# A change to a kernel

A Trainium2 kernel in Tile for eight cores. Each change is traced through the code before it is run; then its result is given, and at the end why.

## The inputs

From the reference program:

~~~python
D_MODEL = 1024
BATCH = 1
SEQ = 2048
DEPTH = 1
GRID_W = 64
N_HEADS = 8
N_KV_HEADS = 2
HEAD_DIM = 64
GQA_GROUP = N_HEADS // N_KV_HEADS
ATTN_WIDTH = N_HEADS * HEAD_DIM
KV_WIDTH = N_KV_HEADS * HEAD_DIM
LRU_WIDTH = D_MODEL - ATTN_WIDTH
LRU_BLOCKS = 8
LRU_BLOCK = LRU_WIDTH // LRU_BLOCKS
LRU_C = 8.0
LRU_CONV_W = 4
D_FF = 3 * D_MODEL
FFN_CONV_W = 3
Q_BLOCK = 128
ROPE_THETA = 10000.0
EPS = 1e-6
IN_WIDTH = ATTN_WIDTH + 2 * KV_WIDTH + 2 * LRU_WIDTH
kernel_name = "hymba_attn_rglru_convffn_encoder"
_drawn_inputs = setup_float32
def setup_float32(seed: int = 0) -> dict:
    key = jax.random.key(0)
    ks = jax.random.split(key, 32)
    f32 = jnp.float32
    def nrm(k, shape, scale):
        return jax.random.normal(k, shape, f32) * scale
    def gain(k, shape):
        return 1.0 + 0.02 * jax.random.normal(k, shape, f32)
    def lam_init(k):
        u = jax.random.uniform(k, (DEPTH, LRU_WIDTH), f32, 0.9, 0.999)
        a = u ** (1.0 / LRU_C)
        return jnp.log(a) - jnp.log1p(-a)
    L = DEPTH
    return {
        "x": jax.random.normal(ks[0], (BATCH, SEQ, D_MODEL), f32),
        "norm1_g": gain(ks[1], (L, D_MODEL)),
        "w_in": nrm(ks[2], (L, D_MODEL, IN_WIDTH), D_MODEL ** -0.5),
        "q_norm_g": gain(ks[3], (L, HEAD_DIM)),
        "k_norm_g": gain(ks[4], (L, HEAD_DIM)),
        "lru_conv_w": nrm(ks[5], (L, LRU_CONV_W, LRU_WIDTH), LRU_CONV_W ** -0.5),
        "lru_conv_b": nrm(ks[6], (L, LRU_WIDTH), 0.01),
        "wa_f": nrm(ks[7], (L, LRU_BLOCKS, LRU_BLOCK, LRU_BLOCK), LRU_BLOCK ** -0.5),
        "ba_f": nrm(ks[8], (L, LRU_BLOCKS, LRU_BLOCK), 0.01),
        "wx_f": nrm(ks[9], (L, LRU_BLOCKS, LRU_BLOCK, LRU_BLOCK), LRU_BLOCK ** -0.5),
        "bx_f": nrm(ks[10], (L, LRU_BLOCKS, LRU_BLOCK), 0.01),
        "lam_f": lam_init(ks[11]),
        "wa_b": nrm(ks[12], (L, LRU_BLOCKS, LRU_BLOCK, LRU_BLOCK), LRU_BLOCK ** -0.5),
        "ba_b": nrm(ks[13], (L, LRU_BLOCKS, LRU_BLOCK), 0.01),
        "wx_b": nrm(ks[14], (L, LRU_BLOCKS, LRU_BLOCK, LRU_BLOCK), LRU_BLOCK ** -0.5),
        "bx_b": nrm(ks[15], (L, LRU_BLOCKS, LRU_BLOCK), 0.01),
        "lam_b": lam_init(ks[16]),
        "w_out": nrm(ks[17], (L, D_MODEL, D_MODEL), D_MODEL ** -0.5),
        "norm2_g": gain(ks[18], (L, D_MODEL)),
        "w_up": nrm(ks[19], (L, D_MODEL, 2 * D_FF), D_MODEL ** -0.5),
        "up_conv_w": nrm(ks[20], (L, FFN_CONV_W, 2 * D_FF), FFN_CONV_W ** -0.5),
        "up_conv_b": nrm(ks[21], (L, 2 * D_FF), 0.01),
        "w_down": nrm(ks[22], (L, D_FF, D_MODEL), D_FF ** -0.5),
        "final_g": gain(ks[23], (D_MODEL,)),
    }
def setup_float32(seed=0):
    import zlib
    import numpy as np
    out = dict(_drawn_inputs(seed))
    spreads = {}
    factors = {'norm1_g': 4.126,
     'q_norm_g': 8.0,
     'k_norm_g': 8.0,
     'ba_f': 43.027,
     'bx_f': 40.27,
     'ba_b': 47.772,
     'bx_b': 43.629,
     'norm2_g': 11.763,
     'up_conv_b': 22.38,
     'final_g': 8.447}
    for name, (base, spread) in spreads.items():
        noise = np.random.default_rng([zlib.crc32(name.encode()), seed]).standard_normal(out[name].shape)
        drawn = base * np.exp(spread * noise) if base else spread * noise
        out[name] = __import__('jax').numpy.asarray(drawn.astype(out[name].dtype))
    for name, factor in factors.items():
        out[name] = (out[name] * factor).astype(out[name].dtype)
    return out
def setup_inputs():
    return {k: jnp.asarray(v).astype(jnp.bfloat16) for k, v in setup_float32(0).items()}
~~~

## The kernel

This version passes the check below. Parts that the changes do not touch are left out, as marked.

~~~python
import numpy as np
import concourse.bass as bass
import concourse.tile as tile
from concourse import mybir
from concourse.libnrt import PhysicalAddress, logical_to_physical_core_id
from concourse.masks import make_identity
from concourse.replica_groups import get_dma_mask_from_physical
F32, BF = mybir.dt.float32, mybir.dt.bfloat16
ACT = mybir.ActivationFunctionType
ALU = mybir.AluOpType
AX = mybir.AxisListType
EPS = 1e-6
GROUPS = [list(range(8))]
def input_shard_spec():
    eight = ("core_a", "core_b", "hbm")
    spec = {"lru_conv_w": (None, None, eight), "lru_conv_b": (None, eight)}
    for s in "fb":
        for n in ("wa_", "wx_"):
            spec[n + s] = (None, eight, None, None)
        for n in ("ba_", "bx_"):
            spec[n + s] = (None, eight, None)
        spec["lam_" + s] = (None, eight)
    return spec
def _rope_tables():
# ... lines 25 to 27 left out
    for half, pos in enumerate((t // 64, t % 64)):
        ang = pos.astype(np.float32)[:, None] * inv[None, :].astype(np.float32)
        o = half * 32
        cos[:, o:o + 16] = cos[:, o + 16:o + 32] = np.cos(ang)
        sin[:, o:o + 16], sin[:, o + 16:o + 32] = -np.sin(ang), np.sin(ang)
    return np.concatenate([cos, sin], axis=1)
# ... lines 34 to 45 left out
def _engine_masks(peers):
    for per in (4, 2, 1):
        free, got = 0xFFFF, {}
        for p in sorted(peers, key=lambda p: bin(p.mask).count("1")):
            m = 0
            for e in range(16):
                if (free & p.mask) >> e & 1 and bin(m).count("1") < per:
# ... lines 53 to 55 left out
        if all(bin(m).count("1") == per for m in got.values()):
            return got, per
    raise AssertionError("no engines")
def _exchange(tc, cc, sem, group_of, src_of, dst_of, acquire):
    for arm in tc.SwitchCoreId([mybir.EngineType.Pool], n=256):
        me = arm.logical % 8
        ranks = group_of(me)
        peers = [_Peer(arm, r) for r in ranks]
        masks, per = _engine_masks(peers)
        cc.remote_dma_fused([
            bass.RemoteDMATransfer(
                dma_engine_mask=masks[p.rank],
                pieces=[([src], [bass.Dst(dst, rid=p.rid, pnc=p.pnc, write_sem=sem.sem)])
                        for src, dst in zip(src_of(k), dst_of(ranks.index(me)))])
            for k, p in enumerate(peers)])
        cc.wait_inc(sem, per * len(ranks), acquire=acquire)
def _gather_to_0(tc, cc, sem, src, dst_of, acquire):
    for arm in tc.SwitchCoreId([mybir.EngineType.Pool], n=256):
        me = arm.logical % 8
        p = _Peer(arm, 0)
        cc.remote_dma_fused([bass.RemoteDMATransfer(
            dma_engine_mask=p.mask, srcs=[src],
            dsts=[bass.Dst(dst_of(me), rid=p.rid, pnc=p.pnc, write_sem=sem.sem)])])
        if me == 0:
# ... lines 80 to 84 left out
            cc.wait_inc(sem, n, acquire=acquire)
def kernel(tc, ins, outs):
# ... lines 87 to 92 left out
    x2d, w_in2, w_out2 = ins["x"][0], ins["w_in"][0], ins["w_out"][0]
    w_up2, w_down2 = ins["w_up"][0], ins["w_down"][0]
    from contextlib import ExitStack
    with ExitStack() as st:
        const = st.enter_context(tc.tile_pool(name="const", bufs=1))
        wts = st.enter_context(tc.tile_pool(name="wts", bufs=1))
# ... lines 99 to 101 left out
        exq = pst.enter_context(tc.tile_pool(name="exq", bufs=3, space=P))
        smp = pst.enter_context(tc.tile_pool(name="smp", bufs=1, space=P))
        smt = smp.tile([128, 4, 128], F32, name="smt")
        sm_next = [0]
        def mx():
            return mxp.tile([128, 1024], F32, name="mx")
        def ex(dt=F32):
            return exq.tile([128, 512 if dt == F32 else 1024], dt, name="ex")
        def sm(shape):
            i = sm_next[0] % 4
            sm_next[0] += 1
            return smt[0:shape[0], i, 0:shape[1]]
        w_out_sb = wts.tile([128, 8, 1024], BF, name="w_out_sb")
        xres = wts.tile([128, 2, 1024], BF, name="xres")
        xhrow = wts.tile([32, 128], BF, name="xhrow")
        fgb = wts.tile([128, 1024], BF, name="fgb")
        mixT = wts.tile([128, 2050], BF, name="mixT")
        rcv2 = [wts.tile([128, 8, 130], BF, name=f"rcv2_{h}") for h in range(2)]
        w_up_sb, w_dn = [], []
        def chunk(j):
            pool = st.enter_context(tc.tile_pool(name=f"chunk{j}", bufs=1, reuse_waits="tile"))
            w_up_sb.append(pool.tile([128, 2, 8, 768], BF, name=f"w_up{j}"))
            w_dn.append(pool.tile([128, 6, 1024], BF, name=f"w_dn{j}"))
        def load_chunk(j):
            for e in range(2):
                c0 = j * 768 + e * 3072
                nc.sync.dma_start(out=w_up_sb[j][:, e], in_=w_up2[:, c0:c0 + 768].rearrange("(k p) c -> p k c", p=128))
            nc.sync.dma_start(out=w_dn[j][:], in_=w_down2[j * 768:j * 768 + 768].rearrange("(i p) d -> p i d", p=128))
# ... lines 130 to 139 stand in the diff
        ptp = attx.enter_context(tc.tile_pool(name="ptp", bufs=24, side="right"))
        ph1 = ExitStack()
        p1 = ph1.enter_context(tc.tile_pool(name="p1", bufs=1, side="right"))
        x_sb = p1.tile([128, 4, 1024], BF, name="x_sb")
        wq_sb = p1.tile([128, 8, 384], BF, name="wq_sb")
        wl_sb = p1.tile([128, 8, 512], BF, name="wl_sb")
        r0 = pid % 4 * 512
        for a in range(4):
            nc.sync.dma_start(out=x_sb[:, a], in_=x2d[bass.ds(r0 + a * 128, 128), :])
# ... lines 149 to 154 stand in the diff
        g2 = p1.tile([128, 2, 64], BF, name="g2")
        grow = const.tile([8, 128], BF, name="grow")
        grow2 = const.tile([8, 128], BF, name="grow2")
        crow = const.tile([96, 2, 128], BF, name="crow")
        lpr = const.tile([128, 4], BF, name="lp")
        wd = const.tile([64, 4], BF, name="wd")
        mask = const.tile([128, 4], F32, name="mask")
        bda = const.tile([128, 128], BF, name="bda")
        bdx = const.tile([128, 128], BF, name="bdx")
        nc.vector.memset(bda[:], 0.0)
        nc.vector.memset(bdx[:], 0.0)
        nc.scalar.dma_start(out=grow[:], in_=ins["norm1_g"][0].rearrange("(k p) -> k p", p=128))
        nc.scalar.dma_start(out=g2[:, 0], in_=ins["q_norm_g"][0:1, :].partition_broadcast(128))
        nc.scalar.dma_start(out=g2[:, 1], in_=ins["k_norm_g"][0:1, :].partition_broadcast(128))
        nc.sync.dma_start(out=rope[:], in_=rope_c[bass.ds(r0, 512), :].rearrange("(a p) d -> p a d", p=128))
        load_in(wq_sb, 0, 256, pid // 4 * 256)
# ... lines 171 to 185 stand in the diff
        nc.vector.memset(eps_t[:], EPS)
        mhalf = const.tile([128, 2], F32, name="mhalf")
        nc.vector.memset(mhalf[:], -0.5)
        ones_f = const.tile([128, 128], F32, name="ones_f")
        nc.vector.memset(ones_f[:], 1.0)
        gT = const.tile([128, 16], F32, name="gT")
        pg = sm([128, 8])
        nc.tensor.matmul(pg, grow[:], ident[0:8, 0:8], start=True, stop=True)
        nc.vector.tensor_copy(gT[:, 0:8], pg)
        lpf = const.tile([128, 4], F32, name="lpf")
        nc.vector.tensor_copy(lpf[:], lpr[:])
        wdf = const.tile([64, 4], F32, name="wdf")
        nc.vector.tensor_copy(wdf[:], wd[:])
        la = const.tile([128, 4], F32, name="la")
        nc.scalar.activation(la[:, 0:1], lpf[:, 2:3], ACT.Abs)
        nc.scalar.activation(la[:, 1:2], la[:, 0:1], ACT.Exp, scale=-1.0)
        nc.scalar.activation(la[:, 2:3], la[:, 1:2], ACT.Ln, bias=1.0)
        nc.vector.scalar_tensor_tensor(la[:, 3:4], lpf[:, 2:3], 0.0, la[:, 2:3], op0=ALU.min, op1=ALU.subtract)
        cl = const.tile([128, 4], F32, name="cl")
        nc.vector.tensor_scalar(cl[:, 0:1], la[:, 3:4], 4.0, None, op0=ALU.mult)
        nc.vector.tensor_scalar(cl[:, 1:2], la[:, 3:4], 8.0, None, op0=ALU.mult)
        nc.vector.tensor_scalar(cl[:, 2:4], lpf[:, 0:2], 0.5, None, op0=ALU.mult)
        lnh = const.tile([128, 1], F32, name="lnh")
        nc.vector.memset(lnh[:], float(np.log(0.5)))
        dg = const.tile([64, 4, 128], BF, name="dg")
        for j in range(4):
            for h in range(2):
                nc.vector.tensor_scalar(dg[:, j, h * 64:h * 64 + 64], ident[0:64, 0:64], wdf[:, j:j + 1], None, op0=ALU.mult)
        sel = const.tile([128, 2, 128], BF, name="sel")
        nc.vector.memset(sel[:], 0.0)
        nc.vector.tensor_copy(sel[0:64, 0, 64:128], ident[0:64, 0:64])
# ... lines 217 to 235 stand in the diff
        hT = p1.tile([128, 8, 512], BF, name="hT")
        for a in range(4):
            if a % 2:
                nc.vector.scalar_tensor_tensor(h_sb[:, a], x_sb[:, a], 1.0, x_sb[:, a], op0=ALU.mult, op1=ALU.mult, accum_out=ss1[:, a:a + 1])
            else:
                nc.scalar.activation(h_sb[:, a], x_sb[:, a], ACT.Square, accum_out=ss1[:, a:a + 1])
        for a in range(4):
            nc.scalar.activation(rs1[:, a:a + 1], ss1[:, a:a + 1], ACT.Ln, scale=1.0 / 1024, bias=eps_t[:])
            nc.scalar.activation(rs1[:, a:a + 1], rs1[:, a:a + 1], ACT.Exp, scale=-0.5)
            nc.vector.tensor_scalar(h_sb[:, a], x_sb[:, a], rs1[:, a:a + 1], None, op0=ALU.mult)
        for kp in range(4):
            pT = ex(BF)
            for e in range(2):
                k = kp * 2 + e
                for a in range(4):
# ... lines 251 to 264 stand in the diff
                z = pz[:, a % 2 * 512:a % 2 * 512 + 384]
# ... lines 266 to 285 stand in the diff
        nc.gpsimd.memset(vaug[:, :, 64:65], 1.0)
# ... lines 287 to 311 stand in the diff
            nc.sync.dma_start(out=crow[(j % 2) * 48:(j % 2) * 48 + 48, j // 2], in_=src.rearrange("(k p) -> k p", p=128))
        gate(w_out_sb[0:1, 0, 0:1])
        gate(w_out_sb[64:65, 0, 0:1])
        for h in range(2):
            nc.sync.dma_start(out=w_out_sb[h * 64:h * 64 + 64], in_=w_out2[h * 512:h * 512 + 512].rearrange("(r p) d -> p r d", p=64))
        for h in range(2):
            gate(xres[0:1, h, 0:1])
            nc.sync.dma_start(out=xres[:, h], in_=x2d[bass.ds(pid * 128 + h * 1024, 128), :])
        for e in range(2):
            gate(w_up_sb[0][0:1, e, 0, 0:1])
        gate(w_dn[0][0:1, 0, 0:1])
        load_chunk(0)
        chunk(1)
        for e in range(2):
            gate(w_up_sb[1][0:1, e, 0, 0:1])
        gate(w_dn[1][0:1, 0, 0:1])
        load_chunk(1)
        for h in range(2):
            base = gpid * 128 + h * 1024
            for e, row in enumerate(((base + 2047) % 2048, (base + 128) % 2048)):
                nc.gpsimd.dma_start(out=xhrow[(h * 2 + e) * 8:(h * 2 + e) * 8 + 8], in_=x2d[bass.ds(row, 1), :].rearrange("o (k p) -> (o k) p", p=128))
        nc.gpsimd.dma_start(out=mask[:], in_=mask_c[bass.ds(gpid, 1), :].partition_broadcast(128))
        nc.gpsimd.dma_start(out=fgb[:], in_=ins["final_g"][None, :].partition_broadcast(128))
        ET = mybir.EngineType
        ms = ExitStack()
# ... lines 337 to 343 stand in the diff
        Aa = lpool.tile([128, 2048], F32, name="A")
        R = lpool.tile([128, 2048], F32, name="R")
        U = lpool.tile([128, 2048], F32, name="U")
        I_ = lpool.tile([128, 2048], BF, name="I_")
        H = lpool.tile([128, 2048], BF, name="H")
        Hb = H[:, ::-1]
        nc.gpsimd.memset(xrp[:, 0:2], 0.0)
        nc.gpsimd.memset(xrp[:, 2050:2052], 0.0)
        nc.gpsimd.tensor_copy(xrp[:, 2:2050].rearrange("p (r t) -> p r t", r=4), rcvl[0:64])
        def hs(hh):
# ... lines 354 to 378 stand in the diff
        def lru_mult(hh):
            nc.scalar.activation(R[:, hs(hh)], R[:, hs(hh)], ACT.Ln, scale=-1.0, bias=1.0)
            nc.scalar.activation(R[:, hs(hh)], R[:, hs(hh)], ACT.Exp, scale=0.5, bias=lnh[:])
            if hh == 0:
                nc.gpsimd.memset(R[:, 0:1], 0.5)
# ... lines 384 to 430 stand in the diff
                nc.tensor.matmul(po, pt[:, o + q * 128:o + q * 128 + 128], vaug[:, kt], start=(kt == 0), stop=(kt == 15))
            rc = ap2.tile([128, 1], F32, name="rc")
# ... lines 433 to 503 stand in the diff
        load_chunk(2)
        attx.close()
        pst.close()
        chunk(3)
        load_chunk(3)
        pdp = st.enter_context(tc.tile_pool(name="pdp", bufs=1, space=P, reuse_waits="tile"))
        pup = st.enter_context(tc.tile_pool(name="pup", bufs=4, space=P, reuse_waits="tile"))
        pmp = st.enter_context(tc.tile_pool(name="pmp", bufs=2, space=P, reuse_waits="tile"))
        def misc(shape, dt=F32):
            return pmp.tile(list(shape), dt, name="misc")
        pg2 = misc([128, 8], BF)
        nc.tensor.transpose(pg2[:], grow2[:], ident[0:8, 0:8])
        nc.vector.tensor_copy(gT[:, 8:16], pg2[:])
        cT = const.tile([128, 2, 96], F32, name="cT")
        for j in range(2):
            pc = misc([128, 96], BF)
            nc.tensor.transpose(pc[:], crow[:, j], ident[0:96, 0:96])
            nc.vector.tensor_copy(cT[:, j], pc[:])
        xhalo = const.tile([128, 2, 2, 8], BF, name="xhalo")
        pxh = misc([128, 32], BF)
        nc.tensor.transpose(pxh[:], xhrow[:], ident[0:32, 0:32])
        nc.vector.tensor_copy(xhalo[:].rearrange("p h e k -> p (h e k)"), pxh[:])
        ff = st.enter_context(tc.tile_pool(name="ff", bufs=1, side="right"))
        ff3 = st.enter_context(tc.tile_pool(name="ff3", bufs=4, side="right"))
        h2T = [ff.tile([128, 8, 130], BF, name=f"h2T{h}") for h in range(2)]
        x1 = [ff.tile([128, 1024], F32, name=f"x1{h}") for h in range(2)]
        fin = [ff.tile([128, 1024], BF, name=f"fin{h}") for h in range(2)]
        def inv_rms(src, junk, tag):
            ss = ff.tile([128, 1], F32, name=tag)
            nc.scalar.activation(junk, src, ACT.Square, accum_out=ss[:])
            nc.gpsimd.tensor_scalar(ss[:], ss[:], 1.0 / 1024, EPS, op0=ALU.mult, op1=ALU.add)
            nc.gpsimd.tensor_tensor(ss[:], ss[:], mhalf[:, 0:1], op=ALU.pow)
            return ss
        def project(h):
            rc = rcv2[h]
            for n in range(2):
                px = misc([128, 512])
                for r in range(8):
                    nc.tensor.matmul(px[:], rc[:, r, 1:129], w_out_sb[:, r, n * 512:n * 512 + 512], start=(r == 0), stop=(r == 7))
                nc.vector.tensor_tensor(x1[h][:, n * 512:n * 512 + 512], px[:], xres[:, h, n * 512:n * 512 + 512], op=ALU.add)
# ... lines 544 to 549 left out
            nc.vector.tensor_tensor(xh[:], pha[:].rearrange("p d e -> p e d"), xhalo[:, h], op=ALU.add)
            sqh = ff.tile([128, 16], F32, name=f"sqh{h}")
            nc.vector.tensor_tensor(sqh[:], xh[:].rearrange("p e d -> p (e d)"), xh[:].rearrange("p e d -> p (e d)"), op=ALU.mult)
# ... lines 553 to 555 left out
            nc.vector.tensor_reduce(rh[:], psh[:].rearrange("p (e d) -> p e d", e=2), axis=AX.X, op=ALU.add)
            nc.gpsimd.tensor_scalar(rh[:], rh[:], 1.0 / 1024, EPS, op0=ALU.mult, op1=ALU.add)
            nc.gpsimd.tensor_tensor(rh[:], rh[:], mhalf[:], op=ALU.pow)
            nc.vector.tensor_scalar(fin[h][:], x1[h][:], ss[:], None, op0=ALU.mult)
            pt = misc([128, 8, 128], BF)
            for k in range(8):
                nc.tensor.transpose(pt[:, k], fin[h][:, k * 128:k * 128 + 128], ident[:])
            nc.vector.tensor_tensor(h2T[h][:, :, 1:129], pt[:], gT[:, 8:16, None].to_broadcast([128, 8, 128]), op=ALU.mult)
            nc.vector.tensor_tensor(rh[:], rh[:], mask[:, h * 2:h * 2 + 2], op=ALU.mult)
            for e in range(2):
                nc.vector.scalar_tensor_tensor(h2T[h][:, :, e * 129], xh[:, e], rh[:, e:e + 1], gT[:, 8:16], op0=ALU.mult, op1=ALU.mult)
        def ffn(h, hooks):
            pd = pdp.tile([128, 1024], F32, name="pd")
            live = {}
            def up(i):
                pu = pup.tile([128, 2, 256], F32, name="pu")
                us = []
                for e in range(2):
                    for k in range(8):
                        nc.tensor.matmul(pu[:, e, 0:130], w_up_sb[i // 6][:, e, k, (i % 6) * 128:(i % 6) * 128 + 128], h2T[h][:, k], start=(k == 0), stop=(k == 7))
                    us.append(pu[:, e, 0:130])
                ys = []
                for e in range(2):
# ... lines 579 to 581 left out
                    nc.scalar.activation(y[:], u[:, 1:129], ACT.Identity, scale=cT[:, 0, 48 + f:49 + f], bias=cT[:, 1, 48 + f:49 + f])
                    ys.append(y)
                for e in range(2):
                    f = e * 24 + i
                    u, y = us[e], ys[e]
                    nc.vector.scalar_tensor_tensor(y[:], u[:, 0:128], cT[:, 0, f:f + 1], y[:], op0=ALU.mult, op1=ALU.add)
                    yb = ff3.tile([128, 128], BF, name=f"yb{e}")
                    nc.vector.scalar_tensor_tensor(yb[:], u[:, 2:130], cT[:, 1, f:f + 1], y[:], op0=ALU.mult, op1=ALU.add)
                    live[i, e] = yb
            def act(i):
                gg = ff3.tile([128, 128], BF, name="gg")
                nc.scalar.activation(gg[:], live[i, 0][:], ACT.Gelu_apprx_tanh)
                gm = ff3.tile([128, 128], BF, name="gm")
                nc.vector.tensor_tensor(gm[:], gg[:], live[i, 1][:], op=ALU.mult)
                live[i, "g"] = gm
            def down(i):
                for n in range(2):
                    nc.tensor.matmul(pd[:, n * 512:n * 512 + 512], live[i, "g"][:], w_dn[i // 6][:, i % 6, n * 512:n * 512 + 512], start=(i == 0), stop=(i == 23))
# ... lines 600 to 611 left out
            nc.vector.tensor_tensor(x2[:], pd[:], x1[h][:], op=ALU.add)
            ss = inv_rms(x2[:], fin[h][:], f"ssf{h}")
            nc.vector.scalar_tensor_tensor(fin[h][:], x2[:], ss[:], fgb[:], op0=ALU.mult, op1=ALU.mult)
        def gather(h, gat):
            with tc.collective(replica_groups=GROUPS, shared_outs=[gat], sems=1, stream=f"gather{h}") as cc:
                _gather_to_0(tc, cc, cc.sems[0], fin[h][:], lambda me: gat[:, me], [gat])
# ... lines 618 to 624 left out
~~~

## The check

Each version is built for the chip and then run in the instruction-level simulator with its race detector on. The run must end, and the outputs must be finite and agree with the reference within bounds. A version can fail by a data race, a semaphore race, a deadlock, NaN or inf, wrong values, a read of memory that it has not written, or a refusal by the build. The simulator fills memory that was never written with NaN and refuses most reads of bytes that still belong to an earlier tile. Tile gives a tile its slot at its first write; tiles of one tag take their slots in the order in which the code first writes them, while other ready work may be reordered; a deadlock over slots is found when the kernel is built.

## Change 1, to the kernel above

~~~diff
--- before.py
+++ after.py
@@ -130,10 +130,12 @@
         chunk(0)
         attx = ExitStack()
         att = attx.enter_context(tc.tile_pool(name="att", bufs=1, side="right"))
-        rcvq = att.tile([128, 4, 1280], BF, name="rcvq")
-        rcvl = att.tile([128, 4, 512], BF, name="rcvl")
         qaug = att.tile([65, 2048], BF, name="qaug")
         kaug = att.tile([65, 2048], BF, name="kaug")
+        qx = att.tile([128, 2048], BF, name="qx")
+        kx = att.tile([128, 2052], BF, name="kx")
+        rcvv = att.tile([128, 4, 256], BF, name="rcvv")
+        rcvl = att.tile([128, 4, 512], BF, name="rcvl")
         vaug = att.tile([128, 16, 65], BF, name="vaug")
         mcol = att.tile([128, 16], BF, name="mcol")
         ap2 = attx.enter_context(tc.tile_pool(name="ap2", bufs=2, side="right"))
@@ -149,6 +151,11 @@
         def load_in(dst, c0, n, src):
             nc.sync.dma_start(out=dst[:, :, c0:c0 + n], in_=w_in2[:, bass.ds(src, n)].rearrange("(k p) c -> p k c", p=128))
         nc.scalar.preload_act_table_set("natural_log_exp_and_others")
+        warm = const.tile([128, 512], BF, name="warm")
+        nc.vector.memset(warm[:], 0.0)
+        pw = ex()
+        for i in range(22):
+            nc.tensor.matmul(pw[:], warm[:, 0:128], warm[:], start=True, stop=True)
         ident = const.tile([128, 128], BF, name="ident")
         make_identity(nc, ident[:])
         rope = p1.tile([128, 4, 128], F32, name="rope")
@@ -171,15 +178,6 @@
         load_in(wq_sb, 256, 64, 512 + pid // 4 * 64)
         load_in(wq_sb, 320, 64, 640 + pid // 4 * 64)
         nc.sync.dma_start(out=grow2[:], in_=ins["norm2_g"][0].rearrange("(k p) -> k p", p=128))
-        for h, t in enumerate("fb"):
-            pr = slice(h * 64, h * 64 + 64)
-            nc.gpsimd.dma_start(out=lpr[pr, 2:3], in_=ins["lam_" + t][0:1, :].rearrange("o p -> p o"))
-            nc.gpsimd.dma_start(out=lpr[pr, 0:1], in_=ins["ba_" + t][0].rearrange("o p -> p o"))
-            nc.gpsimd.dma_start(out=lpr[pr, 1:2], in_=ins["bx_" + t][0].rearrange("o p -> p o"))
-            nc.gpsimd.dma_start(out=lpr[pr, 3:4], in_=ins["lru_conv_b"][0:1, :].rearrange("o p -> p o"))
-            nc.sync.dma_start(out=bda[pr, pr], in_=ins["wa_" + t][0, 0])
-            nc.sync.dma_start(out=bdx[pr, pr], in_=ins["wx_" + t][0, 0])
-        nc.sync.dma_start(out=wd[:], in_=ins["lru_conv_w"][0].rearrange("j p -> p j"))
         load_in(wl_sb, 0, 256, 768 + pid // 4 * 256)
         load_in(wl_sb, 256, 256, 1280 + pid // 4 * 256)
         eps_t = const.tile([128, 1], F32, name="eps_t")
@@ -217,19 +215,26 @@
         nc.vector.tensor_copy(sel[64:128, 1, 64:128], ident[64:128, 64:128])
         CSs = p1.tile([128, 4, 2, 2, 64], F32, name="CSs")
         CS = p1.tile([128, 4, 2, 320], F32, name="CS")
+        g2s = p1.tile([128, 2, 64], BF, name="g2s")
+        nc.gpsimd.tensor_scalar(g2[:, 0], g2[:, 0], 0.125, None, op0=ALU.mult)
+        nc.gpsimd.tensor_copy(g2s[:].rearrange("p w (u v i) -> p (w u) v i", v=2, i=16),
+                              g2[:].rearrange("p w (u v i) -> p (w u) v i", v=2, i=16)[:, :, ::-1])
         for w in range(2):
-            sc = (0.125, 1.0)[w]
-            nc.vector.scalar_tensor_tensor(CSs[:, :, 0, w], rope[:, :, 0:64], sc, g2[:, w, None].to_broadcast([128, 4, 64]), op0=ALU.mult, op1=ALU.mult)
-            for a in range(4):
-                for e in range(2):
-                    nc.vector.scalar_tensor_tensor(
-                        CSs[:, a, 1, w].rearrange("p (u v i) -> p u v i", u=2, v=2)[:, :, e],
-                        rope[:, a, 64:128].rearrange("p (u v i) -> p u v i", u=2, v=2)[:, :, e], sc,
-                        g2[:, w].rearrange("p (u v i) -> p u v i", u=2, v=2)[:, :, 1 - e], op0=ALU.mult, op1=ALU.mult)
+            nc.gpsimd.tensor_tensor(CSs[:, :, 0, w], rope[:, :, 0:64], g2[:, w, None].to_broadcast([128, 4, 64]), op=ALU.mult)
+            nc.gpsimd.tensor_tensor(CSs[:, :, 1, w], rope[:, :, 64:128], g2s[:, w, None].to_broadcast([128, 4, 64]), op=ALU.mult)
         for a in range(4):
             for c in range(2):
                 nc.gpsimd.tensor_copy(CS[:, a, c, 0:256].rearrange("p (h d) -> p h d", d=64), CSs[:, a, c, 0, None].to_broadcast([128, 4, 64]))
                 nc.gpsimd.tensor_copy(CS[:, a, c, 256:320], CSs[:, a, c, 1])
+        for h, t in enumerate("fb"):
+            pr = slice(h * 64, h * 64 + 64)
+            nc.gpsimd.dma_start(out=lpr[pr, 2:3], in_=ins["lam_" + t][0:1, :].rearrange("o p -> p o"))
+            nc.gpsimd.dma_start(out=lpr[pr, 0:1], in_=ins["ba_" + t][0].rearrange("o p -> p o"))
+            nc.gpsimd.dma_start(out=lpr[pr, 1:2], in_=ins["bx_" + t][0].rearrange("o p -> p o"))
+            nc.gpsimd.dma_start(out=lpr[pr, 3:4], in_=ins["lru_conv_b"][0:1, :].rearrange("o p -> p o"))
+            nc.sync.dma_start(out=bda[pr, pr], in_=ins["wa_" + t][0, 0])
+            nc.sync.dma_start(out=bdx[pr, pr], in_=ins["wx_" + t][0, 0])
+        nc.sync.dma_start(out=wd[:], in_=ins["lru_conv_w"][0].rearrange("j p -> p j"))
         ss1 = p1.tile([128, 4], F32, name="ss1")
         rs1 = p1.tile([128, 4], F32, name="rs1")
         h_sb = p1.tile([128, 4, 1024], BF, name="h_sb")
@@ -251,14 +256,15 @@
                     nc.tensor.transpose(pT[:, e * 512 + a * 128:e * 512 + a * 128 + 128], h_sb[:, a, k * 128:k * 128 + 128], ident[:])
             nc.scalar.activation(hT[:, kp * 2], pT[:, 0:512], ACT.Copy, scale=gT[:, kp * 2:kp * 2 + 1])
             nc.vector.tensor_scalar(hT[:, kp * 2 + 1], pT[:, 512:1024], gT[:, kp * 2 + 1:kp * 2 + 2], None, op0=ALU.mult)
-        sndq = p1.tile([128, 4, 512], BF, name="sndq")
-        sndkv = p1.tile([128, 768], BF, name="sndkv")
+        sndq = p1.tile([64, 4, 512], BF, name="sndq")
+        sndk = p1.tile([64, 512], BF, name="sndk")
+        sndv = p1.tile([128, 256], BF, name="sndv")
         sndl = p1.tile([128, 4, 512], BF, name="sndl")
         t1 = p1.tile([128, 4, 320], F32, name="t1")
         t2 = p1.tile([128, 4, 320], F32, name="t2")
         sq = p1.tile([128, 4, 320], F32, name="sq")
         ssh = p1.tile([128, 4, 5], F32, name="ssh")
-        qk = p1.tile([128, 4, 5, 2, 64], BF, name="qk")
+        qk = p1.tile([128, 4, 5, 64], BF, name="qk")
         for ap in range(2):
             pz = mx()
             for a in (ap * 2, ap * 2 + 1):
@@ -266,20 +272,17 @@
                 for k in range(8):
                     nc.tensor.matmul(z, hT[:, k, a * 128:a * 128 + 128], wq_sb[:, k], start=(k == 0), stop=(k == 7))
                 nc.scalar.activation(sq[:, a], z[:, 0:320], ACT.Square)
-                nc.scalar.copy(sndkv[:, 512 + a * 64:576 + a * 64], z[:, 320:384])
+                nc.scalar.copy(sndv[:, a * 64:a * 64 + 64], z[:, 320:384])
+                nc.vector.tensor_reduce(ssh[:, a], sq[:, a].rearrange("p (h d) -> p h d", d=64), axis=AX.X, op=ALU.add)
+                nc.scalar.activation(ssh[:, a], ssh[:, a], ACT.Ln, scale=1.0 / 64, bias=eps_t[:])
+                nc.scalar.activation(ssh[:, a], ssh[:, a], ACT.Exp, scale=-0.5)
                 nc.vector.tensor_tensor(t1[:, a], z[:, 0:320], CS[:, a, 0], op=ALU.mult)
                 nc.vector.tensor_tensor(t2[:, a].rearrange("p (h v i) -> p h v i", v=2, i=16),
                                         z[:, 0:320].rearrange("p (h v i) -> p h v i", v=2, i=16)[:, :, ::-1],
                                         CS[:, a, 1].rearrange("p (h v i) -> p h v i", v=2, i=16), op=ALU.mult)
                 nc.gpsimd.tensor_tensor(t1[:, a], t1[:, a], t2[:, a], op=ALU.add)
-            sl = slice(ap * 2, ap * 2 + 2)
-            nc.vector.tensor_reduce(ssh[:, sl].rearrange("p a h -> p (a h)"), sq[:, sl].rearrange("p a (h d) -> p (a h) d", d=64), axis=AX.X, op=ALU.add)
-            nc.scalar.activation(ssh[:, sl], ssh[:, sl], ACT.Ln, scale=1.0 / 64, bias=eps_t[:])
-            nc.scalar.activation(ssh[:, sl], ssh[:, sl], ACT.Exp, scale=-0.5)
-            for a in (ap * 2, ap * 2 + 1):
-                nc.vector.tensor_tensor(qk[:, a, :, 0], t1[:, a].rearrange("p (h d) -> p h d", d=64),
+                nc.vector.tensor_tensor(qk[:, a], t1[:, a].rearrange("p (h d) -> p h d", d=64),
                                         ssh[:, a, :, None].to_broadcast([128, 5, 64]), op=ALU.mult)
-                nc.gpsimd.tensor_copy(qk[:, a, :, 1], qk[:, a, :, 0])
         nc.gpsimd.memset(mixT[:, 0:1], 0.0)
         nc.gpsimd.memset(mixT[:, 2049:2050], 0.0)
         nc.gpsimd.memset(kaug[64:65, :], 1.0)
@@ -287,25 +290,30 @@
         def half(me):
             return [me // 4 * 4 + k for k in range(4)]
         def xryr(v):
+            px = mx()
             for j in range(2):
-                px = ex()
                 for k in range(8):
-                    nc.tensor.matmul(px[:], wl_sb[:, k, v * 256 + j * 128:v * 256 + j * 128 + 128], hT[:, k], start=(k == 0), stop=(k == 7))
+                    nc.tensor.matmul(px[:, j * 512:j * 512 + 512], wl_sb[:, k, v * 256 + j * 128:v * 256 + j * 128 + 128], hT[:, k], start=(k == 0), stop=(k == 7))
                 for o in range(2):
-                    nc.scalar.copy(sndl[v * 64:v * 64 + 64, j * 2 + o], px[o * 64:o * 64 + 64])
-        with tc.collective(replica_groups=GROUPS, shared_outs=[rcvl[:], rcvq[:]], sems=2, stream="in") as cc:
+                    nc.scalar.copy(sndl[v * 64:v * 64 + 64, j * 2 + o], px[o * 64:o * 64 + 64, j * 512:j * 512 + 512])
+        with tc.collective(replica_groups=GROUPS, shared_outs=[qaug[:], kx[:], rcvv[:], rcvl[:]], sems=2, stream="in") as cc:
+            xryr(0)
             for c in (4, 0, 1, 2, 3):
                 pq = ex(BF)
                 for a in range(4):
-                    nc.tensor.transpose(pq[:, a * 128:a * 128 + 128], qk[:, a, c].rearrange("p e d -> p (e d)"), ident[:])
-                nc.vector.tensor_copy(sndkv[:, 0:512] if c == 4 else sndq[:, c], pq[:, 0:512])
-            _exchange(tc, cc, cc.sems[0], half, lambda k: [sndq[:, k], sndkv[:]], lambda j: [rcvq[:, j, 0:512], rcvq[:, j, 512:1280]], [rcvq[:]])
-            xryr(0)
+                    nc.tensor.transpose(pq[0:64, a * 128:a * 128 + 128], qk[:, a, c], ident[:])
+                if c in (0, 2):
+                    nc.scalar.copy(sndq[:, c], pq[0:64, 0:512])
+                else:
+                    nc.vector.tensor_copy(sndk[:] if c == 4 else sndq[:, c], pq[0:64, 0:512])
+            _exchange(tc, cc, cc.sems[0], half, lambda k: [sndq[:, k], sndk[:], sndv[:]],
+                      lambda j: [qaug[0:64, j * 512:j * 512 + 512], kx[64:128, j * 512:j * 512 + 512], rcvv[:, j]],
+                      [qaug[0:64], kx[64:128, 0:2048], rcvv[:]])
             xryr(1)
             _exchange(tc, cc, cc.sems[1], half, lambda k: [sndl[:, k]], lambda j: [rcvl[:, j]], [rcvl[:]])
         ph1.close()
         def gate(dst):
-            nc.gpsimd.tensor_copy(dst, rcvq[0:1, 0, 0:1])
+            nc.gpsimd.tensor_copy(dst, rcvv[0:1, 0, 0:1])
         gate(crow[0:1, 0, 0:1])
         for j in range(4):
             src = ins["up_conv_w"][0, j] if j < 3 else ins["up_conv_b"][0]
@@ -337,7 +345,7 @@
         ms.enter_context(tc.manual_schedule(engines={ET.PE, ET.Activation, ET.DVE}))
         lr = ExitStack()
         lpool = lr.enter_context(tc.tile_pool(name="lru", bufs=1, side="right"))
-        xrp = lpool.tile([64, 2052], BF, name="xrp")
+        xrp = kx[0:64]
         gy = lpool.tile([128, 2048], BF, name="gy")
         xc = lpool.tile([128, 2048], BF, name="xc")
         xc_rev = xc[64:128, ::-1]
@@ -354,25 +362,23 @@
             return slice(hh * 1024, hh * 1024 + 1024)
         def lru_gelu():
             nc.scalar.activation(gy[64:128], rcvl[64:128].rearrange("p r t -> p (r t)"), ACT.Gelu_apprx_tanh)
-        def lru_conv(hh):
-            pc = mx()
-            for n in range(2):
-                t0 = hh * 1024 + n * 512
-                for j in range(4):
-                    nc.tensor.matmul(pc[:, n * 512:n * 512 + 512], dg[:, j], xrp[:, t0 + j:t0 + j + 512], start=(j == 0), stop=(j == 3))
-            nc.vector.tensor_scalar(xc[0:64, hs(hh)], pc[0:64], lpf[0:64, 3:4], None, op0=ALU.add)
-            nc.scalar.activation(xc_rev[:, hs(hh)], pc[64:128], ACT.Identity, bias=lpf[64:128, 3:4])
-        def lru_gate(hh):
+        def lru_conv(n):
+            pc = ex()
+            t0 = n * 512
+            for j in range(4):
+                nc.tensor.matmul(pc[:], dg[:, j], xrp[:, t0 + j:t0 + j + 512], start=(j == 0), stop=(j == 3))
+            nc.vector.tensor_scalar(xc[0:64, t0:t0 + 512], pc[0:64], lpf[0:64, 3:4], None, op0=ALU.add)
+            nc.scalar.activation(xc_rev[:, t0:t0 + 512], pc[64:128], ACT.Identity, bias=lpf[64:128, 3:4])
+        def lru_gate(n):
             for w, (dst, b) in enumerate(((R, 2), (I_, 3))):
-                pr = mx()
-                for n in range(2):
-                    t0 = hh * 1024 + n * 512
-                    nc.tensor.matmul(pr[:, n * 512:n * 512 + 512], (bda, bdx)[w][:], xc[:, t0:t0 + 512], start=True, stop=True)
-                nc.scalar.activation(dst[:, hs(hh)], pr[:], ACT.Tanh, scale=0.5, bias=cl[:, b:b + 1])
+                pr = ex()
+                t0 = n * 512
+                nc.tensor.matmul(pr[:], (bda, bdx)[w][:], xc[:, t0:t0 + 512], start=True, stop=True)
+                nc.scalar.activation(dst[:, t0:t0 + 512], pr[:], ACT.Tanh, scale=0.5, bias=cl[:, b:b + 1])
         def lru_a(hh):
             nc.scalar.activation(R[:, hs(hh)], R[:, hs(hh)], ACT.Exp, scale=cl[:, 1:2], bias=cl[:, 1:2])
-            nc.vector.tensor_scalar(R[:, hs(hh)], R[:, hs(hh)], 1.0 - 2.0 ** -23, None, op0=ALU.min)
-            nc.vector.tensor_scalar(I_[:, hs(hh)], I_[:, hs(hh)], 1.0, None, op0=ALU.add)
+            nc.gpsimd.tensor_scalar(R[:, hs(hh)], R[:, hs(hh)], 1.0 - 2.0 ** -23, None, op0=ALU.min)
+            nc.gpsimd.tensor_scalar(I_[:, hs(hh)], I_[:, hs(hh)], 1.0, None, op0=ALU.add)
             nc.gpsimd.tensor_tensor(U[:, hs(hh)], I_[:, hs(hh)], xc[:, hs(hh)], op=ALU.mult)
         def lru_a0(hh):
             nc.scalar.activation(Aa[:, hs(hh)], R[:, hs(hh)], ACT.Exp, scale=cl[:, 0:1], bias=cl[:, 0:1])
@@ -384,47 +390,45 @@
             nc.gpsimd.tensor_tensor(U[:, hs(hh)], U[:, hs(hh)], R[:, hs(hh)], op=ALU.mult)
         def lru_scan(hh):
             nc.vector.tensor_tensor_scan(H[:, hs(hh)], Aa[:, hs(hh)], U[:, hs(hh)], H[:, 1023:1024] if hh else 0.0, op0=ALU.mult, op1=ALU.add)
-        def lru_out(hh):
-            ph = mx()
+        def lru_out(n):
+            ph = ex()
+            t0 = n * 512
+            nc.tensor.matmul(ph[:], sel[:, 0], H[:, t0:t0 + 512], start=True, stop=False)
+            nc.tensor.matmul(ph[:], sel[:, 1], Hb[:, t0:t0 + 512], start=False, stop=True)
+            nc.vector.tensor_tensor(mixT[64:128, 1 + t0:513 + t0], ph[64:128], gy[64:128, t0:t0 + 512], op=ALU.mult)
+        nc.gpsimd.tensor_copy(vaug[:, :, 0:64].rearrange("p (r a) d -> p r a d", a=4), rcvv[:].rearrange("p r (a d) -> p r a d", a=4))
+        blocks = [(0, 2), (2, 4), (6, 3), (9, 4), (13, 3)]
+        PTs, live = {}, {}
+        def max_half(i):
+            qt, hh = divmod(i, 2)
+            if hh == 0:
+                live["m2"] = ap2.tile([128, 2], F32, name="m2")
+            ps = mx()
             for n in range(2):
-                t0 = hh * 1024 + n * 512
-                nc.tensor.matmul(ph[:, n * 512:n * 512 + 512], sel[:, 0], H[:, t0:t0 + 512], start=True, stop=False)
-                nc.tensor.matmul(ph[:, n * 512:n * 512 + 512], sel[:, 1], Hb[:, t0:t0 + 512], start=False, stop=True)
-            nc.vector.tensor_tensor(mixT[64:128, 1 + hh * 1024:1025 + hh * 1024], ph[64:128], gy[64:128, hs(hh)], op=ALU.mult)
-        nc.gpsimd.tensor_copy(vaug[:, :, 0:64].rearrange("p (r a) d -> p r a d", a=4), rcvq[:, :, 1024:1280].rearrange("p r (a d) -> p r a d", a=4))
-        def augment():
-            nc.vector.tensor_copy(qaug[0:64].rearrange("p (r t) -> p r t", r=4), rcvq[0:64, :, 0:512])
-            nc.vector.tensor_copy(kaug[0:64].rearrange("p (r t) -> p r t", r=4), rcvq[0:64, :, 512:1024])
-        def max_tile(qt):
-            m2 = ap2.tile([128, 2], F32, name="m2")
-            for hh in range(2):
-                ps = mx()
-                for n in range(2):
-                    rp = slice(n * 64, n * 64 + 64)
-                    nc.tensor.matmul(ps[:, n * 512:n * 512 + 512], rcvq[rp, qt // 4, qt % 4 * 128:qt % 4 * 128 + 128],
-                                     rcvq[rp, hh * 2 + n, 512:1024], start=True, stop=True)
-                nc.vector.tensor_reduce(m2[:, hh:hh + 1], ps[:], axis=AX.X, op=ALU.max)
-            nc.vector.tensor_reduce(mcol[:, qt:qt + 1], m2[:], axis=AX.X, op=ALU.max, negate=True)
+                q, k = ((qaug, kaug), (qx, kx))[n]
+                rp = slice(n * 64, n * 64 + 64)
+                c0 = (hh * 2 + n) * 512
+                nc.tensor.matmul(ps[:, n * 512:n * 512 + 512], q[rp, qt * 128:qt * 128 + 128], k[rp, c0:c0 + 512], start=True, stop=True)
+            nc.vector.tensor_reduce(live["m2"][:, hh:hh + 1], ps[:], axis=AX.X, op=ALU.max)
+            if hh:
+                nc.vector.tensor_reduce(mcol[:, qt:qt + 1], live["m2"][:], axis=AX.X, op=ALU.max, negate=True)
         def max_row(qt):
             pm = sm([1, 128])
             nc.tensor.matmul(pm, mcol[:, qt:qt + 1], ident[:], start=True, stop=True)
             nc.vector.tensor_copy(qaug[64:65, qt * 128:qt * 128 + 128], pm)
-        PTs = {}
-        def exp_part(b, lo, hi):
+        def exp_unit(b, j):
             q0, nq = blocks[b]
             w = nq * 128
             per = 512 // w
-            for k0 in range(lo, hi, per):
-                ps = ex()
-                for i in range(per):
-                    kt = k0 + i
-                    nc.tensor.matmul(ps[:, i * w:i * w + w], kaug[:, kt * 128:kt * 128 + 128], qaug[:, q0 * 128:q0 * 128 + w], start=True, stop=True)
-                pt = ptp.tile([128, 512], BF, name="PT")
-                nc.scalar.activation(pt[:, 0:per * w], ps[:, 0:per * w], ACT.Exp)
-                for i in range(per):
-                    PTs[b, k0 + i] = (pt, i * w)
-        def av_tile(b, q):
-            q0, nq = blocks[b]
+            ps = ex()
+            for i in range(per):
+                kt = j * per + i
+                nc.tensor.matmul(ps[:, i * w:i * w + w], kaug[:, kt * 128:kt * 128 + 128], qaug[:, q0 * 128:q0 * 128 + w], start=True, stop=True)
+            pt = ptp.tile([128, 512], BF, name="PT")
+            nc.scalar.activation(pt[:, 0:per * w], ps[:, 0:per * w], ACT.Exp)
+            for i in range(per):
+                PTs[b, j * per + i] = (pt, i * w)
+        def av_mm(b, q):
             po = sm([128, 65])
             for kt in range(16):
                 pt, o = PTs[b, kt]
@@ -433,71 +437,73 @@
             nc.vector.reciprocal(rc[:], po[:, 64:65])
             ao = ap2.tile([128, 64], BF, name="ao")
             nc.vector.tensor_scalar(ao[:], po[:, 0:64], rc[:], None, op0=ALU.mult)
-            return ao
-        def av_out(b, q, ao):
+            live[b, q] = ao
+        def av_out(b, q):
             pt = sm([64, 128])
-            nc.tensor.matmul(pt, ao[:], ident[:], start=True, stop=True)
+            nc.tensor.matmul(pt, live[b, q][:], ident[:], start=True, stop=True)
             t0 = 1 + (blocks[b][0] + q) * 128
             nc.scalar.copy(mixT[0:64, t0:t0 + 128], pt)
-        def av(b, qs):
-            for q in qs:
-                av_out(b, q, av_tile(b, q))
-        blocks = [(0, 2), (2, 4), (6, 3), (9, 4), (13, 3)]
         def mix_exchange(h, cc):
             _exchange(tc, cc, cc.sems[h], lambda me: list(range(8)),
                       lambda r: [mixT[:, h * 1024 + r * 128:h * 1024 + r * 128 + 130]], lambda j: [rcv2[h][:, j]], [rcv2[h][:]])
-        def M(*qts):
-            for qt in qts:
-                max_tile(qt)
-                if qt:
-                    max_row(qt - 1)
-        M(0, 1, 2)
-        augment()
-        exp_part(0, 0, 8)
-        M(3)
-        exp_part(0, 8, 16)
-        M(4)
-        lru_gelu()
-        lru_conv(0)
-        lru_conv(1)
-        M(5)
-        lru_gate(0)
-        M(6)
-        lru_gate(1)
-        nc.scalar.preload_act_table_set("natural_log_exp_and_others")
-        lru_a0(0)
-        lru_a(0)
-        lru_a0(1)
-        lru_a(1)
-        exp_part(1, 0, 4)
-        M(7)
-        av(0, (0, 1))
-        lru_mult(0)
-        lru_mult(1)
-        exp_part(1, 4, 10)
-        M(8)
-        exp_part(1, 10, 16)
-        M(9)
-        lru_scan(0)
-        exp_part(2, 0, 8)
-        lru_scan(1)
-        av(1, (0, 1, 2, 3))
-        exp_part(2, 8, 16)
-        lru_out(0)
-        lru_out(1)
-        M(10)
-        av(2, (0, 1, 2))
+        def E(b, lo, hi):
+            n = 16 // (512 // (blocks[b][1] * 128))
+            return [(lambda j=j: exp_unit(b, j), b if j == n - 1 else None) for j in range(lo, min(hi, n))]
+        def L(f, *a):
+            return [(lambda: f(*a), None)]
+        work, avq, lag = [], [], []
+        def run_lag():
+            todo, lag[:] = lag[:], []
+            for f in todo:
+                f()
+        def half_slot(h, n_units):
+            if h < 32:
+                max_half(h)
+            run_lag()
+            if h < 32 and h % 2:
+                lag.append(lambda: max_row(h // 2))
+            if avq:
+                bq = avq.pop(0)
+                av_mm(*bq)
+                lag.append(lambda: av_out(*bq))
+            for _ in range(n_units):
+                if work:
+                    f, b = work.pop(0)
+                    f()
+                    if b is not None:
+                        avq.extend((b, q) for q in range(blocks[b][1]))
+        nc.vector.tensor_copy(kaug[0:64], kx[64:128, 0:2048])
+        nc.vector.tensor_copy(qx[64:128], qaug[0:64])
+        for h in range(5):
+            half_slot(h, 0)
+        for n in range(4):
+            work += E(0, 2 * n, 2 * n + 2) + L(lru_conv, n)
+        for h in range(5, 9):
+            half_slot(h, 3)
+        work += L(lru_gelu)
+        for n in range(4):
+            work += L(lru_gate, n)
+        work += L(nc.scalar.preload_act_table_set, "natural_log_exp_and_others")
+        for hh in range(2):
+            work += L(lambda hh=hh: (lru_a0(hh), lru_a(hh)))
+        for h in range(9, 17):
+            half_slot(h, 1)
+        work += E(1, 0, 4) + L(lru_mult, 0) + E(1, 4, 6) + L(lru_mult, 1) + E(1, 6, 10) + L(lru_scan, 0) + E(1, 10, 14)
+        work += L(lru_scan, 1) + E(1, 14, 16) + E(2, 0, 8)
+        for n in range(4):
+            work += L(lru_out, n) + E(2, 8 + 2 * n, 10 + 2 * n)
+        h = 17
+        while work or avq:
+            half_slot(h, 2)
+            h += 1
+        run_lag()
         with tc.collective(replica_groups=GROUPS, shared_outs=[r[:] for r in rcv2], sems=2) as cc:
             mix_exchange(0, cc)
-            M(11, 12, 13)
-            exp_part(3, 0, 8)
-            M(14)
-            exp_part(3, 8, 16)
-            M(15)
-            max_row(15)
-            av(3, (0, 1, 2, 3))
-            exp_part(4, 0, 16)
-            av(4, (0, 1, 2))
+            work += E(3, 0, 16) + E(4, 0, 16)
+            while work or avq or h < 32:
+                half_slot(h, 2)
+                h += 1
+            run_lag()
             mix_exchange(1, cc)
         lr.close()
         chunk(2)
~~~

### Trace

1. The hunks in order.
 - Pools: `rcvq` goes. `qx`, `kx` [128, 2052] and `rcvv` are new in `att`.
 - `warm` plus 22 matmuls into `pw = ex()`.
 - The DMA block that fills `lpr`, `bda`, `bdx` and `wd` leaves its place before `eps_t`.
 - The rope products move to gpsimd through `g2s`, and the same DMA block reappears after the `CS` copies.
 - `sndq` shrinks to 64 partitions, `sndkv` splits into `sndk` and `sndv`, and `qk` loses its duplicate axis.
 - The q/k norm runs per `a`.
 - `xryr` uses one `mx` tile. The first exchange carries three pieces.
 - `gate` reads `rcvv`. `xrp = kx[0:64]`.
 - LRU conv, gate and out go by 512 columns through `ex()`.
 - The schedule becomes `work`, `avq`, `lag` and `half_slot`.

2. Receive layout. Does each element land where its reader looks? Core j's `sndq[:, k]` goes to `qaug[0:64, j*512:...]`, `sndk` to `kx[64:128, j*512:...]`, and `sndv` to `rcvv[:, j]`. `max_half` reads `q[rp, qt*128:...]` and `k[rp, c0:c0+512]`, with c0 of 0 to 1536, so columns 2048 to 2051 of `kx[64:128]` are never read. `qx[64:128]` and `kaug[0:64]` are filled by the two vector copies just before the slots. `kaug[64:65]` has its memset. Rows 0 to 63 of `kx` receive memsets at 0:2 and 2050:2052 and the `rcvl` copy in between. The layout closes on those lines.

3. The exchange count. The wait stays `per * len(ranks)`, while pieces go from two to three. The passing code uses the same formula for one piece (`sndl`) and two, so the count does not follow pieces. What `remote_dma_fused` does inside is not printed.

4. Warm matmuls. `warm` is memset before the loop. `pw` is one F32 bank of 512 columns and nothing reads it. K is 128 and N is 512, both legal.

5. Rope. Does `g2s` reproduce the swap? The old code multiplied half `e` of the sine by half `1 - e` of the gain. `[:, :, ::-1]` on v swaps the same 16-wide halves. Scaling by 0.125 is exact in bf16 and is applied before `g2s` is taken. The operands are all in SBUF, so the Trainium skill's ban on GpSimd touching PSUM is not met here. Values agree.

6. The moved DMA block. Who reads `lpr` and `wd`, and where does that reader stand? The hunk at old line 171 deletes the block between `grow2` and `load_in(wl_sb, ...)`, and ends at `eps_t`. The next hunk begins at old line 217. The lines between are therefore unchanged and in place, and they hold `nc.vector.tensor_copy(lpf[:], lpr[:])` and `nc.vector.tensor_copy(wdf[:], wd[:])`. The new block stands after the `CS` loop, after both.
 In program order `lpf` copies all four columns of `lpr` when nothing has written `lpr`. The only statements that write it are the eight `nc.gpsimd.dma_start(out=lpr[pr, ...])` further down. Likewise `wd` has one writer, `nc.sync.dma_start(out=wd[:], ...)`, also further down.

7. Could dependency tracking put the DMA first? Dependencies follow the traced order. A read followed by a write to the same tile is a write-after-read, which would make the DMA wait for the copy. Reordering of ready work cannot turn that round. Nor does either tile have a slot yet at the read, since a tile gets one at its first write. No memset covers `lpr` or `wd`, unlike `bda` and `bdx`, whose zero fill precedes the block and whose first readers, the gate matmuls, come much later.

8. Downstream. `lpf[:, 2:3]` feeds `la` through Abs, Exp and Ln, then `cl`; `lpf[:, 3:4]` is the conv bias. `wdf` scales `dg`, the conv's stationary operand. Unwritten bytes are NaN in the simulator, so every LRU value would be poisoned if the read itself went through. The first fault is the read.

9. The slots, by hand. E(0) has 8 units of two key tiles. Slots 5 to 8 take 12 units, which are 8 exp and 4 conv. `max_row(1)` is queued at h=3 and runs in slot 4, ahead of the first exp at 5. Slots 9 to 16 take 8 units: gelu, four gates, the preload and two `lru_a` pairs. The 40 units from h=17 run two a slot. Block 1 ends on unit 19, slot 26, and its four `av_mm` run in slots 27 to 30.

10. PT slots, 24 of them. Block 2's tile 8 is the 33rd, reusing the slot of block 1's tile 0. It is unit 29, slot 31, after `av_mm(1, 3)` in slot 30. In the last part, block 4's tile 8 comes in slot 52 and replaces block 3's tile 0, whose last reader runs in slot 51. No cycle appears on in-order PE.

11. LRU order. `xc_rev` is written backwards, so gate n needs all four convs. They precede it. `lru_out` needs both scans through `Hb`, and both come before it in `work`. Closures hold: `h` and `bq` are locals of each `half_slot` call, and `hh=hh` is bound.

12. Banks. The two row tiles of `max_half` write `ps` columns 0:512 and 512:1024, separate banks, which is what the Trainium skill's PSUM page requires of different row tiles. `lru_out` writes one `ex` bank, in order.

13. Space. Phase 1 sheds more from `qk` than `g2s` and `warm` add together. The LRU phase loses `xrp`. The final phase gains about 1 KiB of `const`; its total needs unprinted tiles, so it stays open.

14. Weighing. The reads of `lpr` and `wd` ahead of their only writers are certain on every schedule and come early, before any exchange. The forecast is a read of never-written memory; NaN on the way would be its consequence, and a refusal at build for reading a tile without a slot is the nearest alternative. The partial acquire and the final space total are only possible faults, and the partial acquire comes later.

Verdict before the run: it reads memory that it has not written, or goes out of bounds (chance of passing: 3 in 100).

### Result

The version read memory that it had not written, or went out of bounds.

~~~text
concourse.bass_interp.WorkerFailure: Worker process crashed during simulation: 1 (exit code 1), 2 (exit code 1), 4 (exit code 1), 5 (exit code 1), 6 (exit code 1), 7 (exit code 1), 8 (exit code 1)
Worker 1 raised RuntimeError: Attempt to read data for sbuf tensor lp_189 (id: 33) accessed memory that's uninitialized
(The other workers' errors are in this exception's `raised`, and on stderr.)
~~~

## Trying a fix

Steps 6 to 8 found this fault. `sbuf tensor lp_189` in worker 1's message is the tile `lpr`, named `lp`, read by the `lpf` copy ahead of its DMAs. The message names only that tensor, but `wd` has the same slip at the `wdf` copy. The readers must follow the moved DMA block.

~~~diff
--- before.py
+++ after.py
@@ -191,23 +191,6 @@
         nc.tensor.matmul(pg, grow[:], ident[0:8, 0:8], start=True, stop=True)
         nc.vector.tensor_copy(gT[:, 0:8], pg)
-        lpf = const.tile([128, 4], F32, name="lpf")
-        nc.vector.tensor_copy(lpf[:], lpr[:])
-        wdf = const.tile([64, 4], F32, name="wdf")
-        nc.vector.tensor_copy(wdf[:], wd[:])
-        la = const.tile([128, 4], F32, name="la")
-        nc.scalar.activation(la[:, 0:1], lpf[:, 2:3], ACT.Abs)
-        nc.scalar.activation(la[:, 1:2], la[:, 0:1], ACT.Exp, scale=-1.0)
-        nc.scalar.activation(la[:, 2:3], la[:, 1:2], ACT.Ln, bias=1.0)
-        nc.vector.scalar_tensor_tensor(la[:, 3:4], lpf[:, 2:3], 0.0, la[:, 2:3], op0=ALU.min, op1=ALU.subtract)
-        cl = const.tile([128, 4], F32, name="cl")
-        nc.vector.tensor_scalar(cl[:, 0:1], la[:, 3:4], 4.0, None, op0=ALU.mult)
-        nc.vector.tensor_scalar(cl[:, 1:2], la[:, 3:4], 8.0, None, op0=ALU.mult)
-        nc.vector.tensor_scalar(cl[:, 2:4], lpf[:, 0:2], 0.5, None, op0=ALU.mult)
         lnh = const.tile([128, 1], F32, name="lnh")
         nc.vector.memset(lnh[:], float(np.log(0.5)))
-        dg = const.tile([64, 4, 128], BF, name="dg")
-        for j in range(4):
-            for h in range(2):
-                nc.vector.tensor_scalar(dg[:, j, h * 64:h * 64 + 64], ident[0:64, 0:64], wdf[:, j:j + 1], None, op0=ALU.mult)
         sel = const.tile([128, 2, 128], BF, name="sel")
         nc.vector.memset(sel[:], 0.0)
@@ -236,4 +219,21 @@
             nc.sync.dma_start(out=bdx[pr, pr], in_=ins["wx_" + t][0, 0])
         nc.sync.dma_start(out=wd[:], in_=ins["lru_conv_w"][0].rearrange("j p -> p j"))
+        lpf = const.tile([128, 4], F32, name="lpf")
+        nc.vector.tensor_copy(lpf[:], lpr[:])
+        wdf = const.tile([64, 4], F32, name="wdf")
+        nc.vector.tensor_copy(wdf[:], wd[:])
+        la = const.tile([128, 4], F32, name="la")
+        nc.scalar.activation(la[:, 0:1], lpf[:, 2:3], ACT.Abs)
+        nc.scalar.activation(la[:, 1:2], la[:, 0:1], ACT.Exp, scale=-1.0)
+        nc.scalar.activation(la[:, 2:3], la[:, 1:2], ACT.Ln, bias=1.0)
+        nc.vector.scalar_tensor_tensor(la[:, 3:4], lpf[:, 2:3], 0.0, la[:, 2:3], op0=ALU.min, op1=ALU.subtract)
+        cl = const.tile([128, 4], F32, name="cl")
+        nc.vector.tensor_scalar(cl[:, 0:1], la[:, 3:4], 4.0, None, op0=ALU.mult)
+        nc.vector.tensor_scalar(cl[:, 1:2], la[:, 3:4], 8.0, None, op0=ALU.mult)
+        nc.vector.tensor_scalar(cl[:, 2:4], lpf[:, 0:2], 0.5, None, op0=ALU.mult)
+        dg = const.tile([64, 4, 128], BF, name="dg")
+        for j in range(4):
+            for h in range(2):
+                nc.vector.tensor_scalar(dg[:, j, h * 64:h * 64 + 64], ident[0:64, 0:64], wdf[:, j:j + 1], None, op0=ALU.mult)
         ss1 = p1.tile([128, 4], F32, name="ss1")
         rs1 = p1.tile([128, 4], F32, name="rs1")
~~~

Every column of `lpr` and `wd` is now written before its copy in program order, so each copy waits for the DMAs. `la`, `cl` and `dg` still precede the LRU phase that uses them, and no tile is added. The DMAs wait for nothing the moved instructions produce, so no cycle arises. What remains is a fault hidden behind the early crash, in the three-piece exchange, the shared tile `kx` or the new slots. The printed counts and columns there close. Chance of passing: 77 in 100.

The patched version passed the check.

The pass confirms that the copies of `lpr` and `wd` needed only to stand after their DMAs, and that no second fault that the check catches lay behind the early stop; the patched version was not run on a chip. The patch cures the fault and keeps the later place of the DMA block and the rest of change 1. It gives up only the early place of the setup built from `lpf` and `wdf`. Putting the DMA block back before `eps_t` would also put the writes ahead of the copies, but it would take back the move of the DMAs; that was not run.

## Why change 1 failed

The deciding rule comes from the code's traced order: outside loops, Tile holds a later write behind an earlier read, but by itself never a read behind a write that is traced after it. Before the change the DMA block stood above both copies, and that alone protected them.

A chip would be harmed as well (not run): the two copies would take whatever SBUF held, and the decay, gate biases and conv bias built from `lpf` and the conv taps built from `wdf` would be wrong.

The trace in hindsight. Steps 6 and 7 decided it, and step 8's order, the read as first fault ahead of any NaN downstream, is borne out by the message.

One sentence of step 11 is false: gate n does not need all four convs. It reads columns `t0:t0 + 512` of `xc`, whose lower half comes from conv n and whose upper half, through `xc_rev`, comes from conv 3 - n. All four convs do precede the gates in `work`, so the step's conclusion stands and the verdict is not touched.

The result settles step 14's alternative: the build accepted the program, and the fault appeared in simulation. Step 3 rested on the unprinted inside of `remote_dma_fused`, and step 13's final total on unprinted tiles. The patched version keeps the three-piece exchange and the pools as they were, so its pass supports both in the simulator. Step 14's possible fault over a partial acquire was never worked through in a step of its own; the patched version keeps the same acquire lists.

To carry over. When a change moves the writes that fill tiles further down a Tile kernel, find every first read of those tiles and check that it still stands after the writes in program order; Tile does not order a read behind a write that is traced later.
